# A change to a kernel

A Trainium2 kernel in raw Bass. Each change is traced through the code before it is run; then its result is given, and at the end why.

## The inputs

From the reference program:

~~~python
D_MODEL = 1024
BATCH = 1
SEQ = 256
DEPTH = 4
N_MIXERS = 3
HEAD_DIM = 64
PLE_DIM = 256
D_FF = 4 * D_MODEL
NORM_EPS = 1e-6
NEG_INF = -1e30
Q_BLOCK = 128
REL_BUCKETS = 32
REL_MAX_DIST = 128
REL_HEADS = D_MODEL // HEAD_DIM
DA_HEADS = D_MODEL // (2 * HEAD_DIM)
DA_IN = 3 * D_MODEL
NSA_HEADS = D_MODEL // HEAD_DIM
NSA_KV_GROUPS = 4
NSA_GROUP_SIZE = NSA_HEADS // NSA_KV_GROUPS
NSA_CMP_LEN = 32
NSA_CMP_STRIDE = 16
NSA_CMP_HIDDEN = 256
NSA_SEL_LEN = 64
NSA_TOP_N = 16
NSA_WINDOW = 512
NSA_Q_CHUNK = 64
NSA_FORCE_SCORE = 1e4
NSA_KV_DIM = NSA_KV_GROUPS * HEAD_DIM
NSA_IN = NSA_HEADS * HEAD_DIM + 6 * NSA_KV_DIM + 3 * NSA_HEADS
FOX_HEADS = D_MODEL // HEAD_DIM
FOX_IN = 3 * D_MODEL + FOX_HEADS
N_DA = (DEPTH + 2) // 3
N_NSA = (DEPTH + 1) // 3
N_FOX = DEPTH // 3
DEPTH_2 = 2
D_FF_2 = 2816
SSD_EXPAND = 2
SSD_D_INNER = SSD_EXPAND * D_MODEL
SSD_HEAD_DIM = 64
SSD_HEADS = SSD_D_INNER // SSD_HEAD_DIM
SSD_GROUPS = 4
SSD_HPG = SSD_HEADS // SSD_GROUPS
def setup_inputs(seed=0):
    out = dict(first_inputs(seed))
    for name, value in second_inputs(seed + 1).items():
        if name != "x":
            out[name + "_2"] = value
    return out
def setup_inputs(seed=0):
    import zlib
    import numpy as np
    out = dict(_drawn_inputs(seed))
    spreads = {}
    factors = {'da_subln': 2.905,
     'ln_ffn1_2': 8.0,
     'ln_mix_2': 7.162,
     'conv_b_2': 30.361,
     'd_skip_2': 28.112,
     'ssd_norm_2': 39.371,
     'q_lora_norm_2': 8.0,
     'kv_lora_norm_2': 8.0,
     'q_norm_2': 8.0,
     'k_norm_2': 8.0,
     'ln_ffn2_2': 8.0}
    for name, (base, spread) in spreads.items():
        noise = np.random.default_rng([zlib.crc32(name.encode()), seed]).standard_normal(out[name].shape)
        drawn = base * np.exp(spread * noise) if base else spread * noise
        out[name] = __import__('jax').numpy.asarray(drawn.astype(out[name].dtype))
    for name, factor in factors.items():
        out[name] = (out[name] * factor).astype(out[name].dtype)
    return out
~~~

## The kernel

This version passes the check below. Parts that the changes do not touch are left out, as marked.

~~~python
import math
from contextlib import ExitStack, contextmanager
import numpy as np
import concourse.bass as bass
from concourse import mybir
from concourse.alu_op_type import AluOpType as ALU
F32 = mybir.dt.float32
F32R = mybir.dt.float32r
I32 = mybir.dt.int32
ACT = mybir.ActivationFunctionType
AX = mybir.AxisListType
P = 128
D = 1024
S = 256
NT = S // P
DC = D // P
# ... lines 17 to 28 left out
O_Z, O_XBC, O_DT, O_CQ, O_CKV, O_KR, O_G = 0, 2048, 5120, 5152, 5664, 5920, 5984
# ... lines 30 to 32 left out
        self.eng, self.n, self.per, self.i, self.last = eng, {}, {}, None, None
        self.m = 0
    def adds(self, s, k=1):
        self.n[s] = self.n.get(s, 0) + k
        self.last = s
        return k
    def skip(self, s, k=1):
        self.n[s] = self.n.get(s, 0) + k
    def sofar(self, s, back=0):
        v = self.n.get(s, 0) - back
        if self.i is not None and self.per.get(s, 0):
            return self.i * self.per[s] + v
        return v
    def next(self, s, k=1):
        self.skip(s, k)
        return self.sofar(s)
# ... lines 49 to 64 left out
def shape_constants():
# ... lines 66 to 81 left out
    mask = np.concatenate([np.zeros((P, P), np.float32), tri], axis=1)
# ... lines 83 to 111 left out
def build(nc, d, out, stop=None):
    ctx = ExitStack()
    with ctx:
        sb = lambda n, s, dt=F32: ctx.enter_context(nc.sbuf_tensor(n, s, dt))
        sem = lambda n: ctx.enter_context(nc.semaphore(n))
# ... lines 117 to 120 left out
        yT = sb("yT", [P, DC, S])
        ahl = sb("ahl", [P, DC, 2, S], F32R)
        ah, al = ahl[:, :, 0, :], ahl[:, :, 1, :]
        ar = sb("ar", [P, 14336])
        ar_r = sb("ar_r", [P, 4096], F32R)
        ident = sb("ident", [P, P])
        ones = sb("ones", [P, P])
        cinv = sb("cinv", [P, 32])
        mask = sb("mask", [P, S])
# ... lines 130 to 133 left out
        ps = ctx.enter_context(nc.psum_tensor("ps", [P, 8, 512], F32))
# ... lines 135 to 139 left out
        s_mm = sem("s_mm")
        s_md = sem("s_md")
        s_wd = sem("s_wd")
# ... lines 143 to 157 left out
        s_d = sem("s_d")
        s_u = sem("s_u")
        s_uh = sem("s_uh")
# ... lines 161 to 170 left out
        s_ol = sem("s_ol")
# ... lines 172 to 184 left out
        s_sc = sem("s_sc")
        s_scd = sem("s_scd")
        s_mx = sem("s_mx")
        s_e = sem("s_e")
        s_pt = sem("s_pt")
        s_pc = sem("s_pc")
# ... lines 191 to 240 left out
        s_km = sem("s_km")
# ... lines 242 to 262 left out
        s_cp = sem("s_cp")
        s_ct = sem("s_ct")
        s_cc = sem("s_cc")
        s_cv = sem("s_cv")
        s_vb = sem("s_vb")
# ... lines 268 to 273 stand in the diff
            v = t[:, at:at + n]
            if len(shape) == 2:
                return v
            names = "abcd"[:len(shape) - 1]
            return v.rearrange(f"p ({' '.join(names)}) -> p {' '.join(names)}", **{c: s for c, s in zip(names[1:], shape[2:])})
        qk = view(ar, 0, [P, DC, 2, S])
        vv = view(ar, 4096, [P, NT, D])
        bias = view(ar, 6144, [P, H64, S])
        scb = view(ar, 10240, [P, 2, 2, 384])
        ptb = [view(ar, 11776, [P, 2, 384]), view(ar, 13568, [P, 2, 384])]
        otmp = view(ar, 12544, [P, 2, 2, P])
        orow = yT[:, :, :].rearrange("p c t -> p (c t)").rearrange("p (q n) -> p q n", q=NT)
# ... lines 286 to 294 left out
        bank = lambda b: ps[:, b, :].rearrange("p (g t) -> p g t", g=2)
# ... lines 296 to 300 left out
        def load(E, parts, size, least=P * 8):
# ... lines 302 to 330 left out
        def dve_lo_half(E, part):
# ... lines 332 to 335 left out
            nc.vector.tensor_tensor(wl[:, n, c], raw[:, n, c], wh[:, n, c].bitcast(F32), ALU.subtract).then_inc(done, E.adds(done))
            E.m += part
        def sp_wide(E, w, cols, kc=DC):
# ... lines 339 to 351 left out
        def sp_mlp(E, w1, w2):
            n = w1.shape[1] // S
            strip = lambda u: sp_cols(E, w1[:, S * u:S * u + S], S, DC)
# ... lines 355 to 360 left out
        def sp_glu(E, w13, w2, between=None):
# ... lines 362 to 382 left out
        def dve_lo(E):
            n = E.m
            if n >= len(sizes):
                return
            E.m += 1
            slot = n % NS
            E.eng.wait_ge(s_hi, n + 1)
            nc.vector.tensor_tensor(wl[:, slot, 0:sizes[n]], raw[:, slot, 0:sizes[n]], wh[:, slot, 0:sizes[n]].bitcast(F32), ALU.subtract).then_inc(s_lo, E.adds(s_lo))
        def pe_block(E, cols, kc):
            n = E.m
            E.m += 1
            E.eng.wait_ge(s_lo, n + 1)
            return n, wv(wh, n % NS, cols, kc), wv(wl, n % NS, cols, kc)
        def ends(E, n, last, s):
            last.then_inc(s, E.adds(s))
            read[n] = (s, E.n[s])
        def mm3(o, wa, wb, xa, xb, start, stop):
            nc.tensor.matmul(o, wa, xa, start=start, stop=False)
            nc.tensor.matmul(o, wa, xb, start=False, stop=False)
            return nc.tensor.matmul(o, wb, xa, start=False, stop=stop)
        def pe_T(E, xa, xb, b0, s, cols=S, kc=DC, k0=0, first=True, final=True, width=S, between=None):
            n, a, b = pe_block(E, cols, kc)
            nm = cols // P
# ... lines 406 to 425 left out
        def pe_wide(E, b0, s, between=None, at=DC - 1):
# ... lines 427 to 447 left out
        def pe_pair(E, b0, s, after=None, xa=ah, xb=al, first=True, final=True, s2=None, high=True, highs=DC):
# ... lines 449 to 472 left out
        def pe_rows(E, xa, xb, out, s, cols=512, kcs=(4, 4)):
# ... lines 474 to 490 left out
        def pe_sums(E, pair, pairs, b, at=0):
# ... lines 492 to 521 left out
        def pe_added_sums(E, b, s=s_qv):
# ... lines 523 to 526 left out
        def act_square(E, pair, src, s=s_sq):
# ... lines 528 to 532 left out
        r8, nr2 = view(sm, 252, [P, 2]), view(sm, 254, [P, 2])
# ... lines 534 to 540 left out
        def dve_score_root(E):
            E.eng.wait_ge(s_rt, E.sofar(s_rt))
            nc.vector.tensor_scalar(r8, r2, 0.125, None, ALU.mult).then_inc(s_d, E.adds(s_d))
        def act_normed(E, nch, b, oh, mid=0, hi=0):
# ... lines 545 to 552 left out
        def dve_normed(E, src, gcol, nch, b, oh, ol, mid=0, lo=0):
# ... lines 554 to 557 left out
            def low(c):
                E.eng.wait_ge(s_oh, E.next(s_oh))
                nc.vector.tensor_tensor(ol[:, c, :], tn[:, c, :], oh[:, c, :].bitcast(F32), ALU.subtract).then_inc(s_ol, E.adds(s_ol))
# ... lines 561 to 568 left out
        def act_scaled(E, gcol, squares=True, his=(), chunks=range(DC), freed=False):
            for c in chunks:
# ... lines 571 to 576 left out
                if gcol is None:
                    nc.scalar.activation(ah[:, c, :], xT[:, c, :], ACT.Copy).then_inc(s_oh, E.adds(s_oh))
                else:
                    nc.scalar.activation(ah[:, c, :], xT[:, c, :], ACT.Copy, scale=gcol(c)).then_inc(s_oh, E.adds(s_oh))
                if squares and c % 2:
                    act_square(E, c // 2, xT[:, c - 1:c + 1, :], s_qd)
        def dve_scaled(E, gcol, c):
            E.eng.wait_ge(s_oh, E.next(s_oh))
            if gcol is None:
                nc.vector.tensor_tensor(al[:, c, :], xT[:, c, :], ah[:, c, :].bitcast(F32), ALU.subtract).then_inc(s_ol, E.adds(s_ol))
            else:
                nc.vector.scalar_tensor_tensor(out=al[:, c, :], in0=xT[:, c, :], scalar=gcol(c), in1=ah[:, c, :].bitcast(F32),
                                               op0=ALU.mult, op1=ALU.subtract).then_inc(s_ol, E.adds(s_ol))
        ssq = view(sm, 616, [P, NT, 2])
        def act_rows_post(E, gcol, squares, ahead):
# ... lines 592 to 596 left out
            def square(q, h):
                E.eng.wait_ge(s_mm, E.next(s_mm))
                nc.scalar.activation(sq[:, 4 * q + 2 * h:4 * q + 2 * h + 2, :], bank(4 + 2 * q + h), ACT.Square, accum_out=ssq[:, q, h:h + 1]).then_inc(s_yq, E.adds(s_yq))
            def part(q):
                E.eng.wait_ge(s_yq, E.sofar(s_yq))
                nc.scalar.activation(ssq[:, q, 0:1], ssq[:, q, 0:1], ACT.Identity, scale=1.0 / D, bias=epsc).then_inc(s_yh, E.adds(s_yh))
            def root(q):
                E.eng.wait_ge(s_yh, E.sofar(s_yh))
                E.eng.wait_ge(s_yq, E.sofar(s_yq))
                nc.scalar.activation(std[:, q:q + 1], ssq[:, q, 1:2], ACT.Sqrt, scale=1.0 / D, bias=ssq[:, q, 0:1]).then_inc(s_yd, E.adds(s_yd))
# ... lines 607 to 612 left out
            nc.scalar.activation(orow[:, 1, 0:512], ps[:, 6, :], ACT.Copy, scale=r2[:, 1:2]).then_inc(s_ywa, E.adds(s_ywa))
# ... lines 614 to 619 left out
        def dve_rows_post(E, post, gcol, ahead, squares):
# ... lines 621 to 625 left out
            for q in range(NT):
                E.eng.wait_ge(s_yd, E.next(s_yd))
                nc.vector.reciprocal(r2[:, q:q + 1], std[:, q:q + 1]).then_inc(s_yk, E.adds(s_yk))
# ... lines 629 to 642 left out
        def pe_row_chunks(E, b):
            for c in (2 * b, 2 * b + 1):
                for q in range(NT):
                    o = ps[:, 6 + b % 2, (c % 2) * S + q * P:(c % 2) * S + (q + 1) * P]
                    last = nc.tensor.transpose(o, orow[:, q, c * P:(c + 1) * P], ident[:, :])
            last.then_inc(s_yt, E.adds(s_yt))
        def pe_rows_turned(E):
            E.eng.wait_ge(s_ywa, E.next(s_ywa))
            E.eng.wait_ge(s_ywd, E.next(s_ywd, 3))
            for b in range(2):
                pe_row_chunks(E, b)
# ... lines 654 to 661 stand in the diff
                    if u == 0 and q == 1:
                        E.eng.wait_ge(s_od, E.sofar(s_od))
                        if added is not None:
                            E.eng.wait_ge(s_ca, added)
                    t = slice(q * P, (q + 1) * P)
                    for h in range(2):
                        for k in range(2):
                            w = slice(512 * h, 512 * h + 512)
                            last = mm3(ps[:, 4 + 2 * q + h, :], ah[:, 2 * u + k, t], al[:, 2 * u + k, t], a[:, k, w], b[:, k, w],
# ... lines 671 to 673 left out
                ends(E, blk, last, s_mm if u == 3 else s_wd)
                if u == 0 and late is not None:
                    late()
                if u == 1:
                    pe_p_rows(E)
# ... lines 679 to 681 left out
        def pe_down(E, u, n, s, after=None):
            E.eng.wait_ge(s_hl, E.next(s_hl))
            blk, a, b = pe_block(E, D, 2)
# ... lines 685 to 695 left out
        def pe_down_rows(E, u, n, s, ring=4, glu=False):
# ... lines 697 to 700 left out
            blk, a, b = pe_block(E, D, 2)
# ... lines 702 to 783 left out
        def pe_p_rows(E):
            n, a, b = pe_block(E, S, NT)
            for at, t in enumerate((a, b)):
                for c in range(2):
                    for q in range(NT):
                        last = nc.tensor.transpose(bank(at)[:, c, q * P:(q + 1) * P], t[:, q, c * P:(c + 1) * P].bitcast(F32), ident[:, :])
            ends(E, n, last, s_pt0)
        def pe_embed(E, s, mid=None):
# ... lines 792 to 881 left out
        def pe_glu(E, s_up, final=False, high=True):
# ... lines 883 to 924 left out
        def act_glu(E, final=False):
# ... lines 926 to 986 left out
        def dve_added(E, scale, gcol=None, los=(0, 0, 0, 1), s=s_x, ready=s_md, b0=4):
# ... lines 988 to 999 left out
        v4 = vv.rearrange("p q (j n) -> p q j n", n=P)
        o4 = orow.rearrange("p q (j n) -> p q j n", n=P)
        nm, sums, rs = view(sm, 616, [P, 2, 2, 2]), view(sm, 624, [P, 4, 2, 2]), view(sm, 640, [P, 2, 2, 2])
# ... lines 1003 to 1006 left out
        COLS = ((0, P), (P, 384))
        AHEAD = ((("k", 1),), (("v", 1), ("q", 2)), (("k", 2),), (("v", 2), ("q", 3)), (("k", 3),), (("v", 3),), (), ())
        FIRST = (("q", 0), ("k", 0), ("v", 0), ("q", 1))
        LATER = tuple(s for turn in AHEAD for s in turn)
        def pe_strip(E, kind, b, m, blk, s=s_mm):
            n, wa, wb = blk
            o = ps[:, b, m * S:(m + 1) * S]
            c = slice(m * P, (m + 1) * P)
            for k in range(DC):
                if kind == "v":
                    last = mm3(o, ah[:, k, c], al[:, k, c], wa[:, k, :], wb[:, k, :], m == 0 and k == 0, m == 1 and k == DC - 1)
                else:
                    last = mm3(o, wa[:, k, c], wb[:, k, c], ah[:, k], al[:, k], m == 0 and k == 0, m == 1 and k == DC - 1)
            if m:
                ends(E, n, last, s)
        def act_strip(E, kind, i, b, rooted="k", hi=True):
            if kind in rooted:
                E.skip(s_kd)
            else:
                E.eng.wait_ge(s_mm, E.next(s_mm))
                if kind == "v":
                    for q in range(NT):
                        last = nc.scalar.activation(vv[:, q, S * i:S * i + S], bank(b)[:, q, :], ACT.Copy, scale=r2[:, q:q + 1])
                    last.then_inc(s_ev, E.adds(s_ev))
                else:
                    nc.scalar.activation(qk[:, 2 * i:2 * i + 2, 0, :], bank(b), ACT.Copy).then_inc(s_ev, E.adds(s_ev))
            if hi:
                act_hi(E)
        stb = st[:, :].unsqueeze(1).to_broadcast([P, 2, S])
        def dve_strip(E, kind, i, b):
            E.eng.wait_ge(s_km, E.next(s_km))
            nc.vector.tensor_tensor(qk[:, 2 * i:2 * i + 2, "qk".index(kind), :], bank(b), stb, ALU.mult).then_inc(s_kd, E.adds(s_kd))
        def pe_scores(E, score, j, scd):
            if j >= 2:
                E.eng.wait_ge(s_scd, scd + j - 1)
            for c in range(2):
                for q, (a, b) in enumerate(COLS):
                    mm = score(j, c, slice(q * P, (q + 1) * P), slice(0, b - a), ps[:, 2 * (j % 2) + c, a:b])
            mm.then_inc(s_sc, E.adds(s_sc))
        def evictions(E, rooted):
            evicted, n = {}, {s_ev: E.n.get(s_ev, 0), s_kd: E.n.get(s_kd, 0)}
# ... lines 1048 to 1052 left out
        def pe_attention_strips(E, score, value, wide, evicted, scd, rooted="k", tail=None):
            n, e, pc, od = 8, *(E.n.get(s, 0) for s in (s_e, s_pc, s_od))
            order = FIRST + LATER
            def turn(j):
                E.eng.wait_ge(s_e, e + j + 1)
                if j:
                    E.eng.wait_ge(s_pc, pc + j)
                for c in range(2):
                    for t in range(3):
                        mm = nc.tensor.transpose(ps[:, 4 + c, t * P:(t + 1) * P], scb[:, j % 2, c, t * P:(t + 1) * P], ident[:, :])
                    if c == 0 and j + 2 >= n:
                        mm.then_inc(s_th, E.adds(s_th))
                mm.then_inc(s_pt, E.adds(s_pt))
            def values(j):
                if j + 2 >= n:
                    E.eng.wait_ge(s_ph, E.next(s_ph))
                else:
                    E.eng.wait_ge(s_pc, pc + j + 1)
# ... lines 1071 to 1074 left out
                if j % 2 == 0:
                    E.eng.wait_ge(*evicted["v", j // 2])
                for c in range(2):
                    if c and j + 2 >= n:
                        E.eng.wait_ge(s_pc, pc + j + 1)
# ... lines 1080 to 1082 left out
                    mm = nc.tensor.matmul(o[:, P:P + wide], ptb[j % 2][:, c, 2 * P:], value(j, c, 1), start=False, stop=True)
                mm.then_inc(s_o, E.adds(s_o))
            def begun(s):
                E.eng.wait_ge(*evicted[order[order.index(s) - 1]])
                blk = pe_block(E, S, DC)
# ... lines 1088 to 1091 left out
            for j in range(n):
                if j + 1 < n - 1:
                    if j % 2:
                        E.eng.wait_ge(*evicted["q", (j + 1) // 2])
                        E.eng.wait_ge(*evicted["k", (j + 1) // 2])
                    pe_scores(E, score, j + 1, scd)
                if AHEAD[j]:
                    blk = begun(AHEAD[j][0])
                turn(j)
                if j + 3 == n:
                    pe_scores(E, score, n - 1, scd)
                if j + 2 >= n and tail is not None:
                    tail(j + 2 - n, od)
                if AHEAD[j]:
                    ended(AHEAD[j][0], blk)
                values(j)
                if len(AHEAD[j]) > 1:
                    blk = begun(AHEAD[j][1])
                    ended(AHEAD[j][1], blk)
            for s in (s_e, s_pc, s_od):
                E.skip(s, n)
# ... lines 1113 to 1126 stand in the diff
                    nc.scalar.activation(ptb[j % 2][:, 0, :], ps[:, 4, 0:384], ACT.Copy).then_inc(s_ph, E.adds(s_ph))
                    E.eng.wait_ge(s_pt, E.next(s_pt))
                    nc.scalar.activation(ptb[j % 2][:, 1, :], ps[:, 5, 0:384], ACT.Copy).then_inc(s_pc, E.adds(s_pc))
                    return
                E.eng.wait_ge(s_pt, E.next(s_pt))
                nc.scalar.activation(ptb[j % 2][:, :, :], ps[:, 4:6, 0:384], ACT.Copy).then_inc(s_pc, E.adds(s_pc))
            def square(j):
# ... lines 1134 to 1136 left out
                for q in range(NT):
                    act = nc.scalar.activation(osq[:, j % 2, q, :], o4[:, q, j, :], ACT.Square, accum_out=hs[:, 8 * q + j:8 * q + j + 1])
# ... lines 1139 to 1142 left out
            for j in range(n):
# ... lines 1144 to 1147 left out
                if j + 2 >= n and tail is not None:
                    tail(j + 2 - n)
                if j >= deep and j not in early:
                    probs(j)
                if callable(strips):
                    strips(j)
                else:
                    for kind, i in AHEAD[j]:
                        act_strip(E, kind, i, 7, rooted, hi=j != n - 3)
                if squares and j + 2 == n:
                    probs(n - 1)
# ... lines 1159 to 1161 left out
                    square(j - 1)
                    middle()
            if squares:
                square(n - 2)
# ... lines 1166 to 1188 stand in the diff
                nc.vector.reciprocal(r, sums[:, j % 4]).then_inc(s_d, E.adds(s_d))
                E.eng.wait_ge(s_d, E.sofar(s_d))
                if kind == "da":
                    nc.vector.tensor_scalar(r[:, 1, :], r[:, 1, :], lamn[:, lamL[0]:lamL[0] + 1], None, ALU.mult).then_inc(s_d, E.adds(s_d))
                    E.eng.wait_ge(s_d, E.sofar(s_d))
                if kind == "nsa":
# ... lines 1195 to 1198 left out
                rb = r.unsqueeze(3).to_broadcast([P, 2, NT, wide])
# ... lines 1200 to 1203 left out
                if kind == "da":
                    nc.vector.tensor_tensor(otmp[:, :, :, :], src, rb, ALU.mult).then_inc(s_d, E.adds(s_d))
                    E.eng.wait_ge(s_d, E.sofar(s_d))
                    nc.vector.tensor_tensor(o4[:, :, j, :], otmp[:, 0], otmp[:, 1], ALU.add).then_inc(s_od, E.adds(s_od))
                elif kind == "nsa" and j >= 8:
                    if j > 8:
                        E.eng.wait_ge(s_oa, j - 8)
# ... lines 1211 to 1226 stand in the diff
                    scaled(j + 1)
                if j >= deep and j + 2 < n:
                    scaled(j + 2)
                if j in post:
# ... lines 1231 to 1233 left out
                if callable(strips):
                    strips(j)
                    if j + 1 == deep:
                        scaled(j + 2)
                else:
                    if j + 3 == n:
                        if middle is not None:
                            middle()
                        scaled(n - 1)
                    lows = len(AHEAD[j - 1] if j else FIRST[3:])
                    for _ in range(min(lows, 1) if j + 2 != n else 0):
# ... lines 1245 to 1254 left out
        def pe_scores_heads(keys_of, fox=False):
            def score(j, c, qs, keys, o):
# ... lines 1257 to 1267 left out
        def pe_turn_tail(E):
            def tail(i, od):
                E.eng.wait_ge(s_od, od + 4 + 2 * i)
                for b in ((0, 1), (2,))[i]:
                    pe_turn_bank(E, b, orow)
            def late():
                pe_turn_bank(E, 3, orow)
            return tail, late
        def act_turn(E, scale=1.0, oh=None, banks=range(4)):
            oh = ah if oh is None else oh
            for b in banks:
                E.eng.wait_ge(s_tp, E.next(s_tp))
                for c in (2 * b, 2 * b + 1):
                    sc = scale(c) if callable(scale) else scale
                    last = nc.scalar.activation(oh[:, c, :], bank(b)[:, c % 2, :], ACT.Copy, scale=sc)
                last.then_inc(s_uh, E.adds(s_uh))
        def dve_turn(E, scale=1.0, oh=None, ol=None, banks=range(4)):
            oh, ol = (ah, al) if oh is None else (oh, ol)
            for b in banks:
                E.eng.wait_ge(s_uh, E.next(s_uh))
                for c in (2 * b, 2 * b + 1):
                    sc = scale(c) if callable(scale) else scale
                    last = nc.vector.scalar_tensor_tensor(out=ol[:, c, :], in0=bank(b)[:, c % 2, :], scalar=sc, in1=oh[:, c, :].bitcast(F32),
                                                          op0=ALU.mult, op1=ALU.subtract)
                last.then_inc(s_ol, E.adds(s_ol, 2))
# ... lines 1293 to 1319 left out
        def act_first(E):
            e = E.eng
            e.dma_start(ident[:, :], d["c_ident"]).then_inc(s_in, 16)
# ... lines 1323 to 1327 left out
        def sp_consts(E):
# ... lines 1329 to 1332 left out
            e.dma_start(mask[:, :], d["c_mask"]).then_inc(s_const, 16)
# ... lines 1334 to 1485 left out
        def sp_qkv(E, w, between=None, narrow=None):
# ... lines 1487 to 1497 left out
        def pe_first(E, b, s=s_mm):
            blk = pe_block(E, S, DC)
# ... lines 1500 to 1504 left out
        def pe_value_strip(E, b):
            pe_added_sums(E, 3)
            blk = pe_block(E, S, DC)
# ... lines 1508 to 1510 left out
        def pe_da(E, layer):
            evicted, scd = evictions(E, "k"), E.n.get(s_scd, 0)
            score = pe_scores_heads(lambda j: qk[:, j, 1, :])
# ... lines 1514 to 1523 left out
            if layer == 0:
# ... lines 1525 to 1527 left out
                E.eng.wait_ge(*evicted["q", 0])
                E.eng.wait_ge(*evicted["k", 0])
                pe_scores(E, score, 0, scd)
                E.eng.wait_ge(s_mixa, E.next(s_mixa, 2))
            else:
                blk = pe_block(E, S, DC)
                pe_strip(E, "q", 7, 0, blk)
                E.eng.wait_ge(*evicted["q", 0])
                E.eng.wait_ge(*evicted["k", 0])
# ... lines 1537 to 1567 left out
        def act_subln(E, half):
            E.eng.wait_ge(s_hn, E.sofar(s_hn))
            h = h3[:, :, 4 * half:4 * half + 4]
            nc.scalar.activation(h, h, ACT.Sqrt, scale=1.0 / P, bias=epsc).then_inc(s_mixa, E.adds(s_mixa))
            E.skip(s_mix, 2)
        def dve_subln(E, half):
            E.eng.wait_ge(s_mixa, E.next(s_mixa))
            h = h3[:, :, 4 * half:4 * half + 4]
            nc.vector.reciprocal(h, h).then_inc(s_d, E.adds(s_d))
            E.eng.wait_ge(s_d, E.sofar(s_d))
            E.eng.wait_ge(s_od, E.sofar(s_od))
            for b in (2 * half, 2 * half + 1):
                o, r = o4[:, :, 2 * b:2 * b + 2, :], h3[:, :, 2 * b:2 * b + 2]
                nc.vector.tensor_tensor(o, o, r.unsqueeze(3).to_broadcast([P, NT, 2, P]), ALU.mult).then_inc(s_mix, E.adds(s_mix))
# ... lines 1582 to 1596 left out
        def pe_narrow(E, cols, kc, xa, xb, b, s):
# ... lines 1598 to 1600 left out
            for k in range(kc):
                c = slice(k * cols, k * cols + P)
                last = mm3(ps[:, b, 0:S], wh[:, n % NS, c], wl[:, n % NS, c], xa[:, k], xb[:, k], k == 0, k == kc - 1)
            ends(E, n, last, s)
        def pe_fox(E):
            evicted, scd = evictions(E, "qk"), E.n.get(s_scd, 0)
            score = pe_scores_heads(lambda j: qk[:, j, 1, :], True)
            pe_pair(E, 0, s_km)
            pe_added_sums(E, 3)
            pe_narrow(E, 16, 8, ah, al, 2, s_km)
            pe_spread(E, 3, s_rs)
            pe_first(E, 6)
            E.eng.wait_ge(s_st, E.next(s_st))
            pe_first(E, 7, s_km)
            E.skip(s_mix)
            E.skip(s_mixa)
# ... lines 1617 to 1626 stand in the diff
            nc.scalar.activation(fn[0:H64, :], fn[0:H64, :], ACT.Exp).then_inc(s_a, E.adds(s_a))
            E.eng.wait_ge(E.last, E.sofar(E.last))
            nc.scalar.activation(fn[0:H64, :], fn[0:H64, :], ACT.Ln, bias=1.0).then_inc(s_mixa, E.adds(s_mixa))
        def act_fox(E):
            act_std(E, DC, 3)
            act_strip(E, "q", 0, 0, "qk")
            act_strip(E, "k", 0, 1, "qk")
            E.eng.wait_ge(s_rs, E.next(s_rs))
# ... lines 1635 to 1643 stand in the diff
                E.eng.wait_ge(s_d, E.sofar(s_d))
                nc.vector.tensor_tensor(fpk, fpk, ident[:, at:at + 16:2], ALU.add).then_inc(s_d, E.adds(s_d))
            nc.vector.tensor_scalar(fcl[:, :], mask[:, :], 0.0, None, ALU.mult)
            E.eng.wait_ge(s_d, E.sofar(s_d))
            nc.vector.tensor_copy(fsel[:, :, :], fpk.unsqueeze(2).to_broadcast([P, 8, P])).then_inc(s_d, E.adds(s_d))
# ... lines 1649 to 1651 left out
            h = slice(0, H64)
            dve_strip(E, "q", 0, 0)
            dve_strip(E, "k", 0, 1)
            E.eng.wait_ge(s_km, E.next(s_km))
# ... lines 1656 to 1663 left out
            nc.vector.tensor_tensor(fm[h, :], fm[h, :], fn[h, :], ALU.subtract).then_inc(s_d, E.adds(s_d))
# ... lines 1665 to 1668 left out
            E.eng.wait_ge(E.last, E.sofar(E.last))
            for at in (0, 64):
                nc.vector.tensor_copy(fcl[at:at + H64, :], fc[h, :]).then_inc(s_d, E.adds(s_d))
            E.eng.wait_ge(E.last, E.sofar(E.last))
            for at in (32, 96):
# ... lines 1674 to 1682 stand in the diff
        gat = [view(ar, at, [P, 16, 60]) for at in (10240, 11200)]
        otn = view(ar, 12544, [P, 2, NT, 64])
        gur = [view(ar, 5840, [P, S]), view(ar, 13280, [P, S])]
        gu, gz, ge = (view(ar, 5120 + 240 * k, [P, 2, 2, 60]) for k in range(3))
        pc = qk.rearrange("p (g v) a t -> p g v a t", v=2)[:, :, 0, 1, :].rearrange("p s (h n) -> p s h n", n=32)
# ... lines 1688 to 1692 left out
        yf = yT[:, :, :].rearrange("p c t -> p (c t)")
# ... lines 1694 to 1697 left out
        def sp_nsa(E):
            w = d["nsa_w_in"][0]
            E.eng.wait_ge(s_x, 8)
            strip = lambda at: sp_cols(E, w[:, at:at + S], S, DC)
# ... lines 1702 to 1714 left out
        def pe_nsa(E):
            for name in NSA_EV:
                nsa_ev[name] = E.next(s_ev)
            scd, e, pcs, od = (E.n.get(s, 0) for s in (s_scd, s_e, s_pc, s_od))
            score = pe_scores_heads(lambda j: qk[:, 2 * (j % 8 // 2) + j // 8, 1, :])
            value = lambda j, c, t: (vsel if j < 8 else vwin)[:, t, j % 8, :]
            def evicted(name):
                E.eng.wait_ge(s_ev, nsa_ev[name])
            def hidden(n, b0):
                for h in range(2):
                    blk, a, b = pe_block(E, S, DC)
# ... lines 1726 to 1755 left out
            def turn(j):
                E.eng.wait_ge(s_e, e + j + 1)
                if j:
                    E.eng.wait_ge(s_pc, pcs + j)
                for c in range(2):
                    for t in range(3):
                        mm = nc.tensor.transpose(ps[:, 4 + c, t * P:(t + 1) * P], scb[:, j % 2, c, t * P:(t + 1) * P], ident[:, :])
                mm.then_inc(s_pt, E.adds(s_pt))
            def values(j):
                E.eng.wait_ge(s_pc, pcs + j + 1)
                if j:
                    E.eng.wait_ge(s_od, od + j)
                for c in range(2):
                    o = ps[:, 6, c * S:(c + 1) * S]
                    nc.tensor.matmul(o[:, 0:64], ptb[j % 2][:, c, 0:P], value(j, c, 0), start=True, stop=True)
                    nc.tensor.matmul(o[:, P:P + 64], ptb[j % 2][:, c, P:2 * P], value(j, c, 0), start=True, stop=False)
                    mm = nc.tensor.matmul(o[:, P:P + 64], ptb[j % 2][:, c, 2 * P:], value(j, c, 1), start=False, stop=True)
                mm.then_inc(s_o, E.adds(s_o))
            pe_pair(E, 0, s_km)
            pe_added_sums(E, 3)
            blk = pe_block(E, S, DC)
# ... lines 1777 to 1791 left out
            blk = None
            for j in range(16):
# ... lines 1794 to 1799 left out
                if j in (0, 2, 4, 5):
# ... lines 1801 to 1804 left out
                    blk = pe_block(E, S, DC)
# ... lines 1806 to 1816 left out
                elif j == 6:
                    evicted("kwin")
                    blk = pe_block(E, S, DC)
# ... lines 1820 to 1855 left out
            def late():
# ... lines 1857 to 1967 left out
        def dve_nsa(E):
# ... lines 1969 to 2008 left out
            def added(i):
# ... lines 2010 to 2457 left out
            def low(c):
                E.eng.wait_ge(s_oh, E.next(s_oh))
                nc.vector.tensor_tensor(ol[:, c, :], tn[:, at + c, :], oh[:, c, :].bitcast(F32), ALU.subtract).then_inc(s_ol, E.adds(s_ol))
# ... lines 2461 to 2633 left out
        def pe_mla(E, layer):
# ... lines 2635 to 2699 left out
            def scores(j):
                if j >= 2:
                    E.eng.wait_ge(s_scd, scd + j - 1)
                for product in (score_nope, score_rope):
                    for q, (a, b) in enumerate(COLS):
                        for c in range(2):
                            mm = product(j, c, q, a, b)
                mm.then_inc(s_sc, E.adds(s_sc))
            def turn(j):
                E.eng.wait_ge(s_e, e + j + 1)
                for c in range(2):
                    for t in range(3):
                        mm = nc.tensor.transpose(ps[:, 4 + c, t * P:(t + 1) * P], scb[:, j % 2, c, t * P:(t + 1) * P], ident[:, :])
                mm.then_inc(s_pt, E.adds(s_pt))
            def values(j):
                E.eng.wait_ge(s_pc, pc + j + 1)
                if j:
                    E.eng.wait_ge(s_od, od + j)
                for c in range(2):
                    o = ps[:, 6, c * S:(c + 1) * S]
                    nc.tensor.matmul(o[:, 0:P], ptb[0][:, c, 0:P], vm[:, 0, j, c, :], start=True, stop=True)
                    nc.tensor.matmul(o[:, P:S], ptb[0][:, c, P:2 * P], vm[:, 0, j, c, :], start=True, stop=False)
                    mm = nc.tensor.matmul(o[:, P:S], ptb[0][:, c, 2 * P:], vm[:, 1, j, c, :], start=False, stop=True)
                mm.then_inc(s_o, E.adds(s_o))
# ... lines 2724 to 2743 left out
            def banks(m):
# ... lines 2745 to 2764 left out
        def act_mla(E, layer, gcol):
# ... lines 2766 to 2825 left out
            def probs():
                E.eng.wait_ge(s_pt, E.next(s_pt))
                nc.scalar.activation(ptb[0][:, :, :], ps[:, 4:6, 0:384], ACT.Copy).then_inc(s_pc, E.adds(s_pc))
# ... lines 2829 to 2920 left out
        def dve_mla(E, layer, gcol):
# ... lines 2922 to 2951 left out
            def scaled(j):
                E.eng.wait_ge(s_sc, E.next(s_sc))
                for c in range(2):
                    for q, (a, b) in enumerate(COLS):
                        k = 8 * q + 2 * j + c
                        op = nc.vector.scalar_tensor_tensor(out=scb[:, j % 2, c, a:b], in0=ps[:, 2 * (j % 2) + c, a:b], scalar=rq[:, k:k + 1], in1=mask[:, S - (b - a):],
                                                            op0=ALU.mult, op1=ALU.add)
                op.then_inc(s_scd, E.adds(s_scd))
                E.eng.wait_ge(s_scd, E.sofar(s_scd))
                for q, (a, b) in enumerate(COLS):
                    op = nc.vector.tensor_reduce(nm[:, j % 2, :, q], scb[:, j % 2, :, a:b], AX.X, ALU.max, negate=True)
                op.then_inc(s_mx, E.adds(s_mx))
            def out(j):
                r = rs[:, j % 2]
                E.eng.wait_ge(s_e, E.next(s_e))
                nc.vector.reciprocal(r, sums[:, j % 3]).then_inc(s_d, E.adds(s_d))
                E.eng.wait_ge(s_d, E.sofar(s_d))
                E.eng.wait_ge(s_o, E.next(s_o))
                src = ps[:, 6, :].rearrange("p (c q n) -> p c q n", c=2, q=NT)
                dst = orow.rearrange("p q (j c n) -> p c q j n", c=2, n=P)[:, :, :, j, :]
                nc.vector.tensor_tensor(dst, src, r.unsqueeze(3).to_broadcast([P, 2, NT, P]), ALU.mult).then_inc(s_od, E.adds(s_od))
            def turned(b):
                E.eng.wait_ge(s_uh, E.next(s_uh))
                for c in (2 * b, 2 * b + 1):
                    nc.vector.tensor_tensor(al[:, c, :], bank(b)[:, c % 2, :], ah[:, c, :].bitcast(F32), ALU.subtract).then_inc(s_ol, E.adds(s_ol))
# ... lines 2977 to 2994 left out
            def low(c):
                E.eng.wait_ge(s_oh, E.next(s_oh))
                nc.vector.tensor_tensor(bl[:, c, :], mg[:, c, :], bh[:, c, :].bitcast(F32), ALU.subtract).then_inc(s_ol, E.adds(s_ol))
# ... lines 2998 to 3052 left out
        def _(eng):
# ... lines 3054 to 3068 left out
        def _(eng):
# ... lines 3070 to 3076 left out
            for _ in range(2 * DEPTH2):
                pool_added(E, 4)
        @block.tensor
        def _(eng):
            E = Track(eng)
            pe_start(E)
            for layer in range(DEPTH):
                if layer % 3 == 0:
                    late = pe_da(E, layer)
# ... lines 3086 to 3093 stand in the diff
                pe_second(E, layer)
            if E.m != len(sizes):
                raise ValueError(f"{E.m} blocks used, {len(sizes)} loaded")
        @block.scalar
        def _(eng):
# ... lines 3099 to 3101 left out
            for layer in range(DEPTH):
                if layer % 3 == 0:
                    act_da(E, layer)
                    act_subln(E, 1)
                    act_turn(E, lambda c: subl[:, layer // 3:layer // 3 + 1], banks=(2, 3))
                    act_hi(E)
                elif layer == 1:
# ... lines 3109 to 3120 left out
        def _(eng):
# ... lines 3122 to 3176 left out
~~~

## The check

Each version is built for the chip and then run in the instruction-level simulator with its race detector on. The run must end, and the outputs must be finite and agree with the reference within bounds. A version can fail by a data race, a semaphore race, a deadlock, NaN or inf, wrong values, a read of memory that it has not written, or a refusal by the build. The simulator fills memory that was never written with NaN and refuses most reads of bytes that still belong to an earlier tile.

## Change 1, to the kernel above

~~~diff
--- before.py
+++ after.py
@@ -268,6 +268,9 @@
         s_ca = sem("s_ca")
         s_vz = sem("s_vz")
         s_stl = sem("s_stl")
+        s_pn = sem("s_pn")
+        s_fo = sem("s_fo")
+        s_fe = sem("s_fe")
         scratch = nc.dram_tensor("bias_rows", [H64, 512], F32, kind="Internal").ap()
         def view(t, at, shape):
             n = math.prod(shape[1:])
@@ -654,8 +657,17 @@
         def pe_rows_later(E, k):
             if k in (1, 3):
                 pe_row_chunks(E, 2 + k // 2)
-        def pe_outs(E, late, added=None):
-            for u in range(4):
+        def pe_out_rows(E, blk, u, q):
+            n, a, b = blk
+            t = slice(q * P, (q + 1) * P)
+            for h in range(2):
+                for k in range(2):
+                    w = slice(512 * h, 512 * h + 512)
+                    last = mm3(ps[:, 4 + 2 * q + h, :], ah[:, 2 * u + k, t], al[:, 2 * u + k, t], a[:, k, w], b[:, k, w],
+                               u == 0 and k == 0, u == 3 and k == 1)
+            return last
+        def pe_outs(E, late, added=None, us=range(4)):
+            for u in us:
                 E.eng.wait_ge(s_ol, E.next(s_ol, 2))
                 blk, a, b = pe_block(E, D, 2)
                 for q in range(NT):
@@ -1113,14 +1125,16 @@
             E.skip(s_scd, n)
             for strip in order:
                 E.skip(evicted[strip][0])
+        def act_exps(E, j):
+            E.eng.wait_ge(s_mx, E.next(s_mx))
+            for c in range(2):
+                for q, (a, b) in enumerate(COLS):
+                    x = scb[:, j % 2, c, a:b]
+                    act = nc.scalar.activation(x, x, ACT.Exp, bias=nm[:, j % 2, c, q:q + 1], accum_out=sums[:, j % 4, c, q:q + 1])
+            act.then_inc(s_e, E.adds(s_e))
         def act_attention(E, n, squares=False, strips=None, rooted="k", deep=16, tail=None, middle=None, first=None, early=()):
             def exps(j):
-                E.eng.wait_ge(s_mx, E.next(s_mx))
-                for c in range(2):
-                    for q, (a, b) in enumerate(COLS):
-                        x = scb[:, j % 2, c, a:b]
-                        act = nc.scalar.activation(x, x, ACT.Exp, bias=nm[:, j % 2, c, q:q + 1], accum_out=sums[:, j % 4, c, q:q + 1])
-                act.then_inc(s_e, E.adds(s_e))
+                act_exps(E, j)
             def probs(j):
                 if strips is None and j + 2 >= n:
                     E.eng.wait_ge(s_th, E.next(s_th))
@@ -1166,23 +1180,25 @@
                 square(n - 1)
             else:
                 E.skip(s_od, n)
+        def dve_scaled_scores(E, j, pt, kind, table):
+            E.eng.wait_ge(s_sc, E.next(s_sc))
+            if j >= 2:
+                E.eng.wait_ge(s_pt, pt + j - 1)
+            for q, (a, b) in enumerate(COLS):
+                w = b - a
+                scale = 0.125 if kind == "fox" else r8[:, q:q + 1]
+                tab = bias[:, 2 * (j % 8):2 * (j % 8) + 2, S - w:] if table else mask[:, S - w:].unsqueeze(1).to_broadcast([P, 2, w])
+                op = nc.vector.scalar_tensor_tensor(out=scb[:, j % 2, :, a:b], in0=ps[:, 2 * (j % 2):2 * (j % 2) + 2, a:b], scalar=scale, in1=tab,
+                                                    op0=ALU.mult, op1=ALU.add)
+            op.then_inc(s_scd, E.adds(s_scd))
+            E.eng.wait_ge(s_scd, E.sofar(s_scd))
+            for q, (a, b) in enumerate(COLS):
+                op = nc.vector.tensor_reduce(nm[:, j % 2, :, q], scb[:, j % 2, :, a:b], AX.X, ALU.max, negate=True)
+            op.then_inc(s_mx, E.adds(s_mx))
         def dve_attention(E, n, kind, table, wide=64, strips=None, deep=16, tail=None, middle=None, ahead=(), post={}):
             pt = E.n.get(s_pt, 0)
             def scaled(j):
-                E.eng.wait_ge(s_sc, E.next(s_sc))
-                if j >= 2:
-                    E.eng.wait_ge(s_pt, pt + j - 1)
-                for q, (a, b) in enumerate(COLS):
-                    w = b - a
-                    scale = 0.125 if kind == "fox" else r8[:, q:q + 1]
-                    tab = bias[:, 2 * (j % 8):2 * (j % 8) + 2, S - w:] if table else mask[:, S - w:].unsqueeze(1).to_broadcast([P, 2, w])
-                    op = nc.vector.scalar_tensor_tensor(out=scb[:, j % 2, :, a:b], in0=ps[:, 2 * (j % 2):2 * (j % 2) + 2, a:b], scalar=scale, in1=tab,
-                                                        op0=ALU.mult, op1=ALU.add)
-                op.then_inc(s_scd, E.adds(s_scd))
-                E.eng.wait_ge(s_scd, E.sofar(s_scd))
-                for q, (a, b) in enumerate(COLS):
-                    op = nc.vector.tensor_reduce(nm[:, j % 2, :, q], scb[:, j % 2, :, a:b], AX.X, ALU.max, negate=True)
-                op.then_inc(s_mx, E.adds(s_mx))
+                dve_scaled_scores(E, j, pt, kind, table)
             def out(j):
                 r = rs[:, j % 2]
                 E.eng.wait_ge(s_e, E.next(s_e))
@@ -1211,16 +1227,10 @@
                     nc.vector.tensor_tensor(otn, src, rb, ALU.mult).then_inc(s_od, E.adds(s_od))
                 else:
                     nc.vector.tensor_tensor(dst, src, rb, ALU.mult).then_inc(s_od, E.adds(s_od))
-            if kind == "fox":
-                dve_strip(E, "q", 1, 7)
             scaled(0)
             if strips is None:
                 dve_lo(E)
             for j in range(n):
-                if kind == "fox" and j:
-                    for of, i in AHEAD[j - 1]:
-                        if of == "q":
-                            dve_strip(E, of, i, 7)
                 if j in ahead:
                     out(j - 1)
                 if j < deep and j + 1 < n and (strips is not None or j + 2 < n):
@@ -1617,10 +1627,73 @@
             E.eng.wait_ge(*evicted["q", 0])
             E.eng.wait_ge(*evicted["k", 0])
             E.eng.wait_ge(s_go, E.next(s_go))
-            tail, late = pe_turn_tail(E)
             pe_scores(E, score, 0, scd)
-            pe_attention_strips(E, score, lambda j, c, t: v4[:, t, j, 64 * c:64 * c + 64], 64, evicted, scd, "qk", tail)
-            return late
+            pe_fox_attention(E, score, evicted, scd)
+        def pe_fox_attention(E, score, evicted, scd):
+            order, pc = FIRST + LATER, E.n.get(s_pc, 0)
+            def turn(j):
+                E.eng.wait_ge(s_pn, j + 1)
+                if j:
+                    E.eng.wait_ge(s_pc, pc + j)
+                for c in range(2):
+                    for t in range(3):
+                        mm = nc.tensor.transpose(ps[:, FTURN[j] + c, t * P:(t + 1) * P], scb[:, j % 2, c, t * P:(t + 1) * P], ident[:, :])
+                mm.then_inc(s_pt, E.adds(s_pt))
+            def values(j):
+                E.eng.wait_ge(s_pc, pc + j + 1)
+                if j >= 6:
+                    E.eng.wait_ge(s_scd, scd + 8)
+                elif j >= 2:
+                    E.eng.wait_ge(s_fe, j - 1)
+                if j % 2 == 0:
+                    E.eng.wait_ge(*evicted["v", j // 2])
+                o = bank(FOUT[j])[:, j % 2, :]
+                for c in range(2):
+                    h = slice(64 * c, 64 * c + 64)
+                    nc.tensor.matmul(o[h, :], v4[:, 0, j, h], ptb[j % 2][:, c, 0:S], start=True, stop=False, skip_group_check=True)
+                for c in range(2):
+                    h = slice(64 * c, 64 * c + 64)
+                    mm = nc.tensor.matmul(o[h, P:S], v4[:, 1, j, h], ptb[j % 2][:, c, S:], start=False, stop=True, skip_group_check=True)
+                mm.then_inc(s_fo, E.adds(s_fo))
+            def strip(s, m, blk=None):
+                if m == 0:
+                    E.eng.wait_ge(*evicted[order[order.index(s) - 1]])
+                    blk = pe_block(E, S, DC)
+                pe_strip(E, s[0], 7, m, blk, s_km if s[0] in "qk" else s_mm)
+                return blk
+            for j in range(6):
+                if j % 2:
+                    E.eng.wait_ge(*evicted["q", (j + 1) // 2])
+                    E.eng.wait_ge(*evicted["k", (j + 1) // 2])
+                pe_scores(E, score, j + 1, scd)
+                blk = strip(AHEAD[j][0], 0)
+                turn(j)
+                if j == 5:
+                    pe_scores(E, score, 7, scd)
+                strip(AHEAD[j][0], 1, blk)
+                values(j)
+                for s in AHEAD[j][1:]:
+                    strip(s, 1, strip(s, 0))
+            turn(6)
+            E.eng.wait_ge(s_ol, E.next(s_ol, 2))
+            E.eng.wait_ge(s_fe, 6)
+            E.eng.wait_ge(*evicted["v", 3])
+            blk0 = pe_block(E, D, 2)
+            pe_out_rows(E, blk0, 0, 1)
+            values(6)
+            E.eng.wait_ge(s_ol, E.next(s_ol, 2))
+            blk1 = pe_block(E, D, 2)
+            pe_out_rows(E, blk1, 1, 1)
+            turn(7)
+            ends(E, blk0[0], pe_out_rows(E, blk0, 0, 0), s_wd)
+            values(7)
+            ends(E, blk1[0], pe_out_rows(E, blk1, 1, 0), s_wd)
+            pe_p_rows(E)
+            for s in (s_e, s_pc, s_scd):
+                E.skip(s, 8)
+            for s in order:
+                E.skip(evicted[s][0])
+        FTURN, FOUT = (4,) * 7 + (0,), (6,) * 6 + (2,) * 2
         def act_forget(E):
             act_hi(E)
             E.eng.wait_ge(s_mix, E.next(s_mix))
@@ -1635,9 +1708,38 @@
             act_forget(E)
             act_strip(E, "v", 0, 6, "qk")
             act_strip(E, "q", 1, 7, "qk")
-            act_attention(E, 8, False, None, "qk", tail=lambda i: act_turn(E, banks=(i,)))
-            act_turn(E, banks=(2, 3))
+            def probs(j):
+                E.eng.wait_ge(s_pt, E.next(s_pt))
+                nc.scalar.activation(ptb[j % 2][:, :, :], ps[:, FTURN[j]:FTURN[j] + 2, 0:384], ACT.Copy).then_inc(s_pc, E.adds(s_pc))
+            def out(j):
+                E.eng.wait_ge(s_fo, E.next(s_fo))
+                o = bank(FOUT[j])[:, j % 2, :]
+                if j < 6:
+                    nc.scalar.activation(yT[:, j, :], o, ACT.Copy).then_inc(s_fe, E.adds(s_fe))
+                else:
+                    nc.scalar.activation(ah[:, j, :], o, ACT.Copy).then_inc(s_uh, E.adds(s_uh))
+            def rounded(b):
+                E.eng.wait_ge(s_fe, 2 * b + 2)
+                nc.scalar.activation(ah[:, 2 * b:2 * b + 2, :], yT[:, 2 * b:2 * b + 2, :], ACT.Copy).then_inc(s_uh, E.adds(s_uh))
+            act_exps(E, 0)
+            for j in range(6):
+                probs(j)
+                act_exps(E, j + 1)
+                if j == 5:
+                    E.eng.wait_ge(s_mm, E.sofar(s_mm) + 1)
+                    rounded(0)
+                for n, (kind, i) in enumerate(AHEAD[j]):
+                    act_strip(E, kind, i, 7, "qk", hi=j != 5)
+                    if n == 0:
+                        out(j)
+            probs(6)
+            rounded(1)
+            act_exps(E, 7)
+            rounded(2)
+            out(6)
             act_hi(E)
+            probs(7)
+            out(7)
         def dve_fox(E):
             nc.vector.tensor_tensor(fpk, ident[:, 0:16:2], ident[:, 32:48:2], ALU.add).then_inc(s_d, E.adds(s_d))
             for at in (65, 97):
@@ -1674,9 +1776,51 @@
                 last = nc.vector.tensor_tensor(fcl[at:at + H64, :], fc[h, :], fcl[h, :].bitcast(F32), ALU.subtract)
             last.then_inc(s_go, E.adds(s_go))
             dve_lo(E)
-            dve_attention(E, 8, "fox", False, 64, tail=lambda: dve_turn(E, banks=(0, 1)))
-            dve_turn(E, banks=(2, 3))
+            pt = E.n.get(s_pt, 0)
+            def scaled(j):
+                dve_scaled_scores(E, j, pt, "fox", False)
+            def normalised(j):
+                r, x = rs[:, j % 2], scb[:, j % 2]
+                E.eng.wait_ge(s_e, E.next(s_e))
+                nc.vector.reciprocal(r, sums[:, j % 4]).then_inc(s_d, E.adds(s_d))
+                E.eng.wait_ge(s_d, E.sofar(s_d))
+                for q, (a, b) in enumerate(COLS):
+                    op = nc.vector.tensor_tensor(x[:, :, a:b], x[:, :, a:b], r[:, :, q:q + 1].to_broadcast([P, 2, b - a]), ALU.mult)
+                op.then_inc(s_pn, E.adds(s_pn))
+            def low(c, n):
+                E.eng.wait_ge(s_uh, E.next(s_uh))
+                x = yT[:, c:c + 2, :] if n == 2 else bank(FOUT[c])[:, c % 2:c % 2 + 1, :]
+                nc.vector.tensor_tensor(al[:, c:c + n, :], x, ah[:, c:c + n, :].bitcast(F32), ALU.subtract).then_inc(s_ol, E.adds(s_ol, n))
+            dve_strip(E, "q", 1, 7)
+            scaled(0)
             dve_lo(E)
+            for j in range(6):
+                if j:
+                    for of, i in AHEAD[j - 1]:
+                        if of == "q":
+                            dve_strip(E, of, i, 7)
+                    normalised(j)
+                scaled(j + 1)
+                if j == 0:
+                    normalised(0)
+                if j == 5:
+                    scaled(7)
+                    normalised(6)
+                    low(0, 2)
+                lows = len(AHEAD[j - 1] if j else FIRST[3:])
+                dve_lo(E)
+                for of, i in AHEAD[j]:
+                    if of == "k":
+                        dve_strip(E, of, i, 7)
+                for _ in range(lows - 1):
+                    dve_lo(E)
+            low(2, 2)
+            normalised(7)
+            low(4, 2)
+            low(6, 1)
+            dve_lo(E)
+            low(7, 1)
+            E.skip(s_pt, 8)
         qn = lambda c: qk[:, c, 0, :]
         vsel = view(ar, 4096, [P, NT, DC, 64])
         vwin = view(ar, 5120, [P, NT, DC, 64])
@@ -3086,8 +3230,11 @@
                 elif layer == 1:
                     late = pe_nsa(E)
                 else:
-                    late = pe_fox(E)
-                pe_outs(E, late, 4 if layer == 1 else None)
+                    pe_fox(E)
+                if layer == 2:
+                    pe_outs(E, None, us=(2, 3))
+                else:
+                    pe_outs(E, late, 4 if layer == 1 else None)
                 pe_mlp(E)
                 pe_ple(E)
             for layer in range(DEPTH2):
~~~

### Trace

1. Hunks in order.
- New semaphores `s_pn`, `s_fo`, `s_fe`.
- `pe_out_rows` is added (banks `4 + 2*q + h`), and `pe_outs` gains `us`.
- `act_exps` and `dve_scaled_scores` are lifted out with unchanged bodies.
- The fox strips leave `dve_attention`.
- `pe_fox_attention` is new: transposes into `FTURN`, value matmuls into `FOUT` banks 6 and 2, strips in bank 7, early out rows in banks 4 to 7.
- `act_fox` gets `probs`, `out`, `rounded` (writes `ptb`, `yT`, `ah`).
- `dve_fox` gets `normalised` (`scb` in place, `s_pn`) and `low` (`al`, `s_ol`).
- Layer 2 calls `pe_outs(us=(2, 3))`.

2. Names and shapes. `FTURN` and `FOUT` are assigned in `build` before the engine blocks run. `o[h, :]` is 64 partitions by 256 columns, `lhsT` is [128, 64], and `rhs` is `ptb[:, c, 0:256]`. Blocks t=0 and t=1 hold keys 0..127 against queries 0..255. Block t=2 holds keys 128..255 against queries 128..255 and goes to `o[h, P:S]`. Output partition 64c+d is feature 128j+64c+d, the chunk layout of `ah`. For c=1 the output starts at partition 64, a legal column position. Each DVE operation has at most one PSUM input.

3. Written bits. The Trainium skill, "PSUM — Partial Sum Buffer", states that a start matmul clears the bits of the whole bank only on the quadrants it writes. Here c=0 covers quadrants 0 and 1, and c=1 covers 2 and 3. The second start therefore leaves the first group's bits set, and both later matmuls accumulate. `values(j+1)` clears bits, not data, in the other half. In `pe_out_rows`, q=1 (banks 6, 7) and q=0 (banks 4, 5) start at u=0 and stop at u=3 in `pe_outs`. Between them `values(6)` and `values(7)` use bank 2, `turn(7)` and `pe_p_rows` use banks 0 and 1. The open groups stay intact.

4. Bank 6, PE write against ACT read. `values(j)` writes half `j % 2`, and `out(j)` reads the same half. Does `values(j)` wait for `out(j-1)`, which reads the other half of the same bank? The explicit wait `s_fe >= j - 1` for j ≥ 2 covers only `out(j-2)`. The same page warns that disjoint columns of one bank still collide, so another edge is needed. `values(j)` also waits `s_pc >= pc + j + 1`, raised on completion of `probs(j)`. ACT issues `out(j-1)` in trip j-1 before `probs(j)`. The page states that the ScalarE queue is strict FIFO, which is a statement of queue order. For j=1, 2 and 5 alike the read `out(j-1)` precedes `probs(j)` on that queue, and the write follows the completion of `probs(j)`. In the other direction, `out(j)` waits `s_fo` j+1, and `values(j+1)` is the next writer. This edge runs through queue order plus a semaphore, not through the reader's own increment; the same-byte overlap, `out(j-2)`, has the direct `s_fe` wait.

5. Bank 2 for j = 6, 7. `values(6)` waits `s_scd >= scd + 8`, so `scaled(7)` has finished reading banks 2 and 3. `out(6)` waits `s_fo` 7 and `low(6, 1)` reads bank 2 half 0 after `s_uh`. Can `values(7)` write half 1 while `low(6, 1)` reads half 0 on DVE? `values(7)` waits `s_pc` 8 from `probs(7)`. ACT order is `out(6)`, `act_hi`, `probs(7)`. `low(6, 1)` waits only for `out(6)`. On PE the waits before `values(7)` include `s_ol` at +4 (`low(0,2)`, `low(2,2)`), `s_lo` for blk1, `s_pn` 8, `s_pc` 8 and `s_scd >= scd + 8`.

6. Does `s_lo` for blk1 cover it? Count the DVE lows. One precedes `pt`, and one follows `scaled(0)`. Then `lows` is 1, 1, 2, 1, 2, 1 for j = 0..5, which is 8. One follows `low(6, 1)`. The old code's loop is partly left out, so the absolute block index is not printed. After `begun` order, PE consumes nine LATER strips (`k1 v1 q2 k2 v2 q3 k3 v3` is eight, corrected: eight), then blk0, blk1, the p block. The low before `pt` is followed by nine lows up to the loop's end. `k1` is needed in trip 0, before `turn(0)`; `v3` in trip 5.

7. Which block is the last `dve_lo`? If it were blk1's, PE would wait for it before `turn(7)`. It follows `low(6, 1)`, which needs `out(6)`, which needs `values(6)`, already issued before blk1. `out(6)` follows `rounded(2)` and `act_exps(7)`, none needing `turn(7)`. That is feasible. ACT side: `act_hi` follows `out(6)`, and `dve_lo` waits `s_hi`. In the loop ACT issues his for seven strips (`hi=j != 5`), plus those of `v0` and `q1` before it. DVE's trip j low count copies the strips of trip j-1, so loop lows pair with the his of `q1`, `k1`, `v1 q2`, `k2`, `v2 q3`, `k3`: 1, 1, 2, 1, 2, 1. This matches, and the final `act_hi` pairs with the final `dve_lo`.

8. Index of those blocks. The hi after `q1` has its low at the end of trip 0, after `scaled(1)`. PE needs `k1` before `turn(0)` and `v1` after `values(0)`. Working back: the hi in `act_forget` pairs with the low before `pt`, and `v0`'s hi pairs with the low after `scaled(0)`. PE's `pe_first(E, 7, s_km)` consumes `q1` before `s_go`, while the low before `pt` comes after the `s_go` increment. That low is therefore `k1` or later. If it is `k1`, then `v1` follows, the eight loop lows are `q2 k2 v2 q3 k3 v3 blk0 blk1`, and the final low is the p block. It is later than blk1 in every case, since ten lows precede it, starting at `k1` at the earliest. So `s_lo` for blk1 does not cover `low(6, 1)`.

9. Consequence. `s_pn` 8 comes from `normalised(7)`, which precedes `low(4, 2)` and `low(6, 1)` on DVE. No wait before `values(7)` follows `low(6, 1)`. PE writes bank 2 columns 256..511 while DVE may read columns 0..255 on all quadrants. The bytes are disjoint, but the bank and quadrants are shared. The page states that this collides whatever the columns. Timing is plausible: `out(6)` releases DVE, and `values(7)` follows after `act_hi`, `probs(7)` and twelve matmuls. `out(7)` on ACT likewise has no edge from `low(6, 1)`.

10. Remaining places. `rounded(0)` overwrites `ah` chunks 0, 1 after `s_mm` for `v3`, the last strip reading `ah`. `al` follows through `s_uh`. `pe_out_rows` q=1 waits `s_fe` 6 and `evicted["v", 3]` for banks 6 and 7. For q=0, `values(6)` waited for `probs(6)`, freeing banks 4 and 5. `turn(7)` writes banks 0 and 1 after `s_scd` 8. `pe_p_rows` follows `values(7)`, hence `probs(7)`. `scaled(7)` waits `s_pt` 6 for `turn(5)`. `s_ol` counts are 2+2 early, then 2 and 1+1 in `pe_outs`. The `s_od` wait under `u == 0` is skipped. `normalised(6)` at j=5 needs `act_exps(6)`, issued before `rounded(0)`, so no cycle forms.

11. Weighing. Counts, values and deadlock checks close. The unordered pair of step 9, `low(6, 1)` against `values(7)` and `out(7)` in bank 2, is the open fault. It is a bank conflict on disjoint bytes, reported only if the detector judges by bank. The forecast is a data race.

Verdict before the run: it fails with a data race (chance of passing: 42 in 100).

### Result

The version failed with a data race.

~~~text
PsumBankConflict: PSUM bank conflict (core 0): PE WRITE(ps) and the earlier DVE READ(ps) both use PSUM bank 2, partitions 0-31, and nothing orders them: the earlier instruction is DVE instruction #770 and engine PE is only synchronized with DVE instructions through #768.
Prior Instruction I-26191 : DVE TensorTensor wait:S[s_uh]>=14 out=[dt.float32r@ahl_set+3328:[[4096, 128], [1, 256]]] in=[dt.float32@ps_set+1024:[[4096, 128], [1, 256]], dt.float32@ahl_set+3072:[[4096, 128], [1, 256]]] op=AluOpType.subtract  update:S[s_ol]++1
Current Instruction I-7260 :  PE Matmult wait:S[s_scd]>=32 out=[dt.float32@ps_set+1280:[[4096, 64], [1, 256]]] in=[dt.float32@ar_set+13568:[[14336, 128], [1, 256]], dt.float32@ar_set+4992:[[14336, 128], [1, 64]]] start_tensor_calc=True stop_tensor_calc=False tile_size=(128, 64) tile_position=(0, 0) 
~~~

## Trying a fix

Step 9 found it: DVE #770 is `low(6, 1)`, reading bank 2 at `ps_set+1024`; `values(7)` writes at `+1280`, synchronized only through #768. PE needs an `s_ol` wait before `values(7)`: `low(4, 2)` adds two and `low(6, 1)` one, hence three.

~~~diff
--- before.py
+++ after.py
@@ -1687,4 +1687,5 @@
             turn(7)
             ends(E, blk0[0], pe_out_rows(E, blk0, 0, 0), s_wd)
+            E.eng.wait_ge(s_ol, E.sofar(s_ol) + 3)
             values(7)
             ends(E, blk1[0], pe_out_rows(E, blk1, 1, 0), s_wd)
~~~

The wait ends only after `low(6, 1)`, which depends on `values(6)` and nothing later on PE, so no cycle forms. `low(7, 1)` increments after `values(7)`, hence after the wait. The tracker does not move, so `pe_outs` keeps its two waits of two. `out(7)` inherits the order through `s_fo`. The main risk is a later fault, in the phases after this one, that the conflict hid; a pass is likelier than not. Chance of passing: 77 in 100.

The patched version passed the check.

The pass confirms that the wait cures the reported conflict in the simulator; the patched version was not run on a chip. It gives up the overlap of `values(7)` with `low(4, 2)` and `low(6, 1)`. "PE needs an `s_ol` wait" is too strong: giving j=7 its own bank 3, already freed by `s_scd >= scd + 8`, would separate the accesses too. No other place is shown to need mending.

## Why change 1 failed

The Trainium skill, "PSUM — Partial Sum Buffer", decides it: two engines that access one bank and quadrant at the same time collide even at disjoint columns. Before the change the outputs were read on DVE, whose `out(j)` itself raises `s_od`; PE likely waited on that in left-out lines. On a chip, overlapping accesses give status 1004 and mostly wrong data for the reader.

The trace in hindsight. Step 9 decided it, naming the reported pair. Step 6's "nine LATER strips" is false: 1+2+1+2+1+1 = 8, corrected in place.

Step 8 rested on left-out lines. "That low is therefore `k1` or later" does not follow, since PE could wait for `q1`'s low after the `s_go` increment. The message bears out the conclusion that `s_lo` does not cover the read.

The result settles step 11's doubt: the checker judges by bank. Step 4's queue-order edge on bank 6 raised no report, which settles nothing for the chip. Step 9's second pair, `out(7)` against `low(6, 1)`, is ordered in the patched version, since `out(7)` waits for `values(7)`.

To carry over. When a raw Bass change packs consecutive matmul outputs into two halves of one PSUM bank, list every engine that reads the first half, including a second reader such as the low-part subtract. Each read that shares a quadrant with the write to the other half needs a wait chain that orders it before or after that write, or the second output needs its own bank.
